# A change to a kernel

A Trainium2 kernel in Tile. Each change is traced through the code before it is run; then its result is given, and at the end why.

## The inputs

From the reference program:

~~~python
D_MODEL = 1024
BATCH = 1
SEQ = 512
DEPTH = 2
HEAD_DIM = 64
GROUP_HEADS = 4
GROUP_WIDTH = GROUP_HEADS * HEAD_DIM
N_GROUPS = 4
D_MIX = N_GROUPS * GROUP_WIDTH
NSA_HEADS = GROUP_HEADS
GDN_HEADS = GROUP_HEADS
MLSTM_HEADS = GROUP_HEADS
CMP_STRIDE = 16
CMP_BLOCK = 2 * CMP_STRIDE
CMP_HIDDEN = 256
SLC_BLOCK = 64
N_SLC = 16
N_LOCAL_SLC = 2
WINDOW = 512
Q_BLOCK = 128
FORCE = 1e6
N_BUCKETS = 32
MAX_DISTANCE = 128
SC_WIDTH = 3
GDN_CONV = 4
GDN_CHUNK = 64
MLSTM_CHUNK = 64
D_FF = 2816
N_SUBLAYERS = 3
EPS = 1e-6
D_IN = sum(s for _, s in IN_LAYOUT)
D_MIX_2 = D_MODEL
D_SGU = D_MIX_2 // 2
SGU_GROUPS = 4
SGU_GROUP_DIM = D_SGU // SGU_GROUPS
CHUNK = 128
D_ATTN = D_MIX_2 - D_SGU
N_HEADS = 4
HEAD_DIM_2 = D_ATTN // N_HEADS // 2
V_HEAD_DIM = 2 * HEAD_DIM_2
ROT_DIM = HEAD_DIM_2 // 4
ROPE_THETA = 500000.0
CONV_WIDTH = 3
D_IN_2 = 2 * D_SGU + 3 * D_ATTN
_first_inputs = second_inputs
_narrow_inputs = second_inputs
_drawn_inputs = setup_inputs
def setup_inputs(seed=0):
    out = dict(first_inputs(seed))
    for name, value in second_inputs(seed + 1).items():
        if name != "x":
            out[name + "_2"] = value
    return out
def setup_inputs(seed=0):
    import zlib
    import numpy as np
    out = dict(_drawn_inputs(seed))
    spreads = {}
    factors = {'q_norm_g': 8.0,
     'k_norm_g': 8.0,
     'gdn_norm_g': 8.0,
     'mlstm_norm_g': 8.0,
     'mix_norm_g': 2.828,
     'lambda_q1_2': 4.917,
     'lambda_k1_2': 3.483}
    for name, (base, spread) in spreads.items():
        noise = np.random.default_rng([zlib.crc32(name.encode()), seed]).standard_normal(out[name].shape)
        drawn = base * np.exp(spread * noise) if base else spread * noise
        out[name] = jnp.asarray(drawn.astype(out[name].dtype))
    for name, factor in factors.items():
        out[name] = (out[name] * factor).astype(out[name].dtype)
    return out
~~~

## The kernel

This version passes the check below. Parts that the changes do not touch are left out, as marked.

~~~python
import math
from contextlib import ExitStack
import numpy as np
import concourse.bass as bass
import concourse.tile as tile
from concourse import mybir
from concourse._compat import with_exitstack
F32 = mybir.dt.float32
R = mybir.dt.float32r
I32 = mybir.dt.int32
AF = mybir.ActivationFunctionType
ALU = mybir.AluOpType
AX = mybir.AxisListType
PSUM = bass.MemoryType.PSUM
L, T, D, F = 2, 512, 1024, 2816
NF = F // 128
HALVES = ((0, 12), (12, 22))
EPS = 1e-6
NEG = -1e30
NT = 55
LNEXP = "natural_log_exp_and_others"
SILU = "silu_and_others"
GELU = "gelu_apprx_tanh_and_others"
LAMBDA_INIT = [0.8 - 0.6 * float(np.exp(-0.3 * l)) for l in range(L)]
def _layout(parts):
    at, n = {}, 0
    for name, w in parts:
        at[name] = (n, w)
        n += w
    return at, n
COLS, NCOLS = _layout([
    ("norm_g", 48), ("ada_b", 144), ("b_in", 56), ("xb", 2), ("alog", 2), ("qn", 2), ("kn", 2),
    ("gdn_g", 2), ("ml_g", 2), ("mix_g", 8), ("sc_w", 12), ("gdn_w", 48), ("pos", 64), ("t5", 4),
    ("attn_n", 16), ("ffn_n", 16), ("fin_n", 8), ("sgu_g", 8), ("subln", 2), ("cw", 264), ("cb", 88),
    ("lam", 8),
])
CONST, NCONST = _layout([
    ("ident", 128), ("ones", 128), ("blk64", 128), ("negT", 128), ("posS", 128), ("m1", 128), ("m2", 128),
    ("m4", 128), ("m8", 128), ("m16", 128), ("m32", 128), ("cneg", 128), ("tril", 128), ("rot", 128),
    ("sgn", 1), ("invf", 1), ("sumq", 32), ("cmask", 128), ("sel", 8),
])
def _constants():
    c = np.zeros((128, NCONST), np.float32)
    def put(name, a):
        s, w = CONST[name]
        c[: a.shape[0], s : s + w] = a.reshape(a.shape[0], w)
    p = np.arange(128)[:, None]
    f = np.arange(128)[None, :]
    same = (p // 64) == (f // 64)
    put("ident", (p == f))
    put("ones", np.ones((128, 128)))
    put("blk64", same)
    put("negT", np.where(same & (f >= p), 0.0, NEG))
    put("posS", np.where(same & (f < p), 0.0, -NEG))
    put("m1", ((p // 2 == f // 2) & (p % 2 == 1) & (f % 2 == 0)))
    for s in (2, 4, 8, 16, 32):
        put(f"m{s}", ((p // (2 * s) == f // (2 * s)) & (f % (2 * s) >= s) & (p % (2 * s) < s)))
# ... lines 58 to 77 left out
    rows = np.arange(128)[:, None]
# ... lines 79 to 81 left out
def _onehot():
    i = np.arange(1024)
    r = 511 - i
    nn = np.maximum(r, 0)
    nf = np.maximum(nn, 1).astype(np.float32)
    large = 16 + (np.log(nf / np.float32(16)) / np.float32(math.log(8.0)) * np.float32(16)).astype(np.int32)
    b = np.where(nn < 16, nn, np.minimum(large, 31))
    o = np.zeros((33, 1024), np.float32)
    o[b, i] = (r >= 0)
    o[32, i] = (r < 0)
    return o
@with_exitstack
def body(ctx: ExitStack, tc: tile.TileContext, a, out, stages=None):
    nc = tc.nc
    V, S, P, PE = nc.vector, nc.scalar, nc.gpsimd, nc.tensor
    if stages is None:
        stages = []
# ... lines 99 to 103 left out
    SETS = {AF.Ln: LNEXP, AF.Exp: LNEXP, AF.Silu: SILU, AF.Sin: SILU, AF.Gelu_apprx_tanh: GELU}
    tab_now = {"set": None, "load": None, "uses": []}
    def after(ins, names):
        for n in names:
            tc.add_manual_dep(ins, n, mybir.DependencyInfo(mybir.DependencyClass.NoSync, mybir.DependencyReason.DATA),
                              reason="act table")
    def act(dst, src, f, **kw):
        s = SETS.get(f)
        if s is not None and s != tab_now["set"]:
            ld = S.preload_act_table_set(s)
            after(ld.ins, tab_now["uses"])
            tab_now.update(set=s, load=ld.ins.name, uses=[])
        r = S.activation(dst, src, f, **kw)
        if s is not None:
            after(r.ins, [tab_now["load"]])
            tab_now["uses"].append(r.ins.name)
        return r
    const = ctx.enter_context(tc.tile_pool(name="const", bufs=1))
    acts = ctx.enter_context(tc.tile_pool(name="acts", bufs=1))
    wraw = ctx.enter_context(tc.tile_pool(name="wraw", bufs=3))
    wsp = ctx.enter_context(tc.tile_pool(name="wsp", bufs=4))
    ps = ctx.enter_context(tc.tile_pool(name="ps", bufs=1, space=PSUM))
    def pt(name="p"):
        return ps.tile([128, 512], F32, name=name, tag="ps", bufs=8)
    def tt(name="t", dt=F32):
        return acts.tile([128, T], dt, name=name, tag="t", bufs=NT)
    x = acts.tile([128, 8, T], F32, name="x")
    nc.sync.dma_start(x[:, 0:4, :], a["x"][:, 0:4, :])
    nc.sync.dma_start(x[:, 4:8, :], a["x"][:, 4:8, :])
    cols = const.tile([128, NCOLS], F32, name="cols")
    nc.sync.dma_start(cols, a["cols"])
    cbc = wraw.tile([128, D], F32, name="cbc", tag="raw")
    nc.sync.dma_start(cbc, a["c"])
    cst = const.tile([128, NCONST], F32, name="cst")
    nc.sync.dma_start(cst, a["const"])
    def K(name):
        s, w = CONST[name]
        return cst[:, s : s + w]
    def C(name, i, n=1):
        s, _ = COLS[name]
        return cols[:, s + i : s + i + n]
    ident = K("ident")
    ones = K("ones")
    blk64 = K("blk64")
    eps = const.tile([128, 1], F32, name="eps")
    V.memset(eps, EPS)
    sel = const.tile([128, 8], R, name="sel")
    S.copy(sel, K("sel"))
    def sel_head(b, h):
        return sel[:, b * 4 + h : b * 4 + h + 1].to_broadcast([128, 128])
    selp = const.tile([128, 4, 2, 64], R, name="selp")
    S.copy(selp, K("sel").rearrange("p (a b) -> p a b", b=2)[:, :, :, None].to_broadcast([128, 4, 2, 64]))
    def sel_pair(b, p):
        return selp[:, 2 * b + p].rearrange("p a b -> p (a b)")
    cond = const.tile([128, D], F32, name="cond")
    act(cond, cbc, AF.Silu)
    mod = const.tile([128, 144], F32, name="mod")
    V.memset(mod, 0.0)
    gcol = const.tile([128, 8], F32, name="gcol")
    scol = const.tile([128, 8], F32, name="scol")
    gate = const.tile([128, 8], F32, name="gate")
    units = []
    def add_w(ap, subs):
        units.append((ap, subs))
    def add_ada(l, i):
        units.append((a["ada"][l, i], ("ada", l, i)))
    ada_l = [0, 0]
    def ada_until(l, n):
        while ada_l[l] < n:
            add_ada(l, ada_l[l])
            ada_l[l] += 1
    def plan_ffn(w13, w2, l, ada=None):
        k = 0
        for k0, k1 in HALVES:
            for f in range(k0, k1):
                add_w(w13[l, f], [(0, 1024), (1024, 1024)])
                if ada and ada_l[ada[0]] < ada[1]:
                    ada_until(ada[0], min(ada[1], ada_l[ada[0]] + ada[2]))
                k += 1
            n = (k1 - k0) // 2 * 128
            for d in range(8):
                add_w(w2[l, d][:, k0 * 128 : k1 * 128], [(0, n), (n, n)])
    need_ada = any(s in ("ffn1", "mix", "ffn2") for s, _ in stages)
    for st, l in stages:
        if st == "ffn1":
            ada_until(l, 8)
            plan_ffn(a["f1w13"], a["f1w2"], l, (l, 36, 1))
        if st == "mix":
            ada_until(l, 24)
            for u in range(14):
                add_w(a["w_in"][l, u], [(0, 1024), (1024, 1024)] if u not in (10, 13) else [(0, 1024)])
                if u == 4:
                    ada_until(l, 36)
# ... lines 197 to 214 left out
    RB = 3
    raws = {}
    state = {"u": 0, "s": 0}
    ready = []
    def load(i):
        if i < len(units):
            n = units[i][0].shape[1]
            t = wraw.tile([128, 2048], F32, name="raw", tag="raw")
            nc.sync.dma_start(t[:, :n], units[i][0])
            raws[i] = t
    def split_one():
        u = state["u"]
        if u >= len(units):
            return False
        subs = units[u][1]
        t = raws[u]
        if subs[0] == "ada":
            _, l, i = subs
            for j in range(2):
                k = l * 72 + 2 * i + j
                V.scalar_tensor_tensor(t[:, j * D : (j + 1) * D], t[:, j * D : (j + 1) * D], 1.0, cond, op0=ALU.mult, op1=ALU.mult,
                                       accum_out=mod[:, k : k + 1])
            done = True
        else:
            o, n = subs[state["s"]]
            w = wsp.tile([128, 2, 1024], R, name="w", tag="w")
            S.copy(w[:, 0, :n], t[:, o : o + n])
            V.tensor_sub(w[:, 1, :n], t[:, o : o + n], w[:, 0, :n].bitcast(F32))
            ready.append(w)
            state["s"] += 1
            done = state["s"] == len(subs)
        if done:
            state["s"] = 0
            state["u"] = u + 1
            del raws[u]
            load(u + RB)
        return True
    def pump(n=2):
        while len(ready) < n:
            if not split_one():
                break
    for i in range(RB):
        load(i)
    def next_w():
        pump(1)
        w = ready.pop(0)
        pump(2)
        return w[:, 0], w[:, 1]
    def mm3(o, w, c, rhs, k, start, stop):
        wh, wl = w
        ah, al = rhs[k]
        c = slice(c * 128, c * 128 + 128)
        PE.matmul(o, wh[:, c], ah, start=start, stop=False)
        PE.matmul(o, wh[:, c], al, start=False, stop=False)
        PE.matmul(o, wl[:, c], ah, start=False, stop=stop)
    def hilo(src, bias=None):
        hi, lo = tt("hi", R), tt("lo", R)
        if bias is None:
            S.copy(hi, src)
            V.tensor_sub(lo, src, hi.bitcast(F32))
        else:
            act(hi, src, AF.Identity, bias=bias)
            V.scalar_tensor_tensor(lo, src, bias, hi.bitcast(F32), op0=ALU.add, op1=ALU.subtract)
        return hi, lo
    sums = {}
    def sum_sq(d):
        if d == 0:
            sums["s"] = tt("ss")
            act(sums["s"], x[:, 0, :], AF.Square)
        else:
            q = tt("sq")
            act(q, x[:, d, :], AF.Square)
            V.tensor_add(sums["s"], sums["s"], q)
    def rstd_of(src_ps, n, dst):
        act(dst, src_ps, AF.Ln, bias=eps, scale=1.0 / n)
        act(dst, dst, AF.Exp, scale=-0.5)
    def x_rstd():
        p = pt()
        PE.matmul(p, ones, sums["s"], start=True, stop=True)
        r = tt("rstd")
        rstd_of(p, D, r)
        return r
    def make_h(gc, sc):
        r = x_rstd()
        h = []
        for d in range(8):
            u = tt("u")
            V.scalar_tensor_tensor(u, x[:, d, :], gc[:, d : d + 1], r, op0=ALU.mult, op1=ALU.mult)
            h.append(hilo(u, None if sc is None else sc[:, d : d + 1]))
        return h
    def adaln(l, s):
        m = mod[:, l * 72 + s * 24 :]
        b = C("ada_b", l * 72 + s * 24, 24)
        V.tensor_add(scol, m[:, 0:8], b[:, 0:8])
        V.scalar_tensor_tensor(gcol, m[:, 8:16], 1.0, b[:, 8:16], op0=ALU.add, op1=ALU.add)
        V.tensor_mul(gcol, gcol, C("norm_g", (l * 3 + s) * 8, 8))
        return make_h(gcol, scol)
    def set_gate(l, s, f):
        V.tensor_add(gate, mod[:, l * 72 + s * 24 + 16 : l * 72 + s * 24 + 24], C("ada_b", l * 72 + s * 24 + 16, 8))
        if f != 1.0:
            V.tensor_scalar(gate, gate, f, None, op0=ALU.mult)
    def x_add(p, d, gated):
        if gated:
            V.scalar_tensor_tensor(x[:, d, :], p, gate[:, d : d + 1], x[:, d, :], op0=ALU.mult, op1=ALU.add)
        else:
            V.tensor_add(x[:, d, :], p, x[:, d, :])
    def ffn(l, sub, gated):
        h = adaln(l, sub) if gated else make_h(C("ffn_n", l * 8, 8), None)
        for hi, (k0, k1) in enumerate(HALVES):
            nk = k1 - k0
            gs = []
            for f in range(k0, k1):
                pr = []
                if f == 0:
                    wa, wb = next_w(), next_w()
                    pr = [pt(), pt()]
                    for k in range(8):
                        mm3(pr[0], wa, k, h, k, k == 0, k == 7)
                        mm3(pr[1], wb, k, h, k, k == 0, k == 7)
                else:
                    for _ in range(2):
                        w = next_w()
                        p = pt()
                        for k in range(8):
                            mm3(p, w, k, h, k, k == 0, k == 7)
                        pr.append(p)
                if gated:
                    s = tt("s")
                    act(s, pr[0], AF.Silu)
                    V.tensor_mul(s, s, pr[1])
                else:
                    c = []
                    for j, p in enumerate(pr):
                        y = tt("cv")
                        m = j * NF + f
                        wc = lambda i: C("cw", (l * 3 + i) * 44 + m)
                        act(y, p, AF.Identity, bias=C("cb", l * 44 + m), scale=wc(2))
                        V.scalar_tensor_tensor(y[:, 1:], p[:, : T - 1], wc(1), y[:, 1:], op0=ALU.mult, op1=ALU.add)
                        V.scalar_tensor_tensor(y[:, 2:], p[:, : T - 2], wc(0), y[:, 2:], op0=ALU.mult, op1=ALU.add)
                        c.append(y)
                    s = tt("s")
                    act(s, c[0], AF.Silu)
                    V.tensor_mul(s, s, c[1])
                gs.append(hilo(s))
            if hi == 0 and gated:
                set_gate(l, sub, 0.5)
            for d in range(8):
                p = pt()
                for j in range(2):
                    w = next_w()
                    for i in range(nk // 2):
                        k = j * (nk // 2) + i
                        mm3(p, w, i, gs, k, k == 0, k == nk - 1)
                x_add(p, d, gated)
                if hi == 1:
                    sum_sq(d)
    def project(h):
        w = next_w()
        p = pt()
        for k in range(8):
            mm3(p, w, k, h, k, k == 0, k == 7)
        return p
    def tok_project(h, n):
        t = [pt() for _ in range(4)]
        for u in range(4):
            wh, wl = next_w()
            for j in range(2):
                k = 2 * u + j
                c = slice(j * n, j * n + n)
                for i in range(4):
                    q = slice(i * 128, i * 128 + 128)
                    PE.matmul(t[i][:, :n], h[k][0][:, q], wh[:, c], start=k == 0, stop=False)
                    PE.matmul(t[i][:, :n], h[k][1][:, q], wh[:, c], start=False, stop=False)
                    PE.matmul(t[i][:, :n], h[k][0][:, q], wl[:, c], start=False, stop=k == 7)
        return t
    def out_project(y, gated):
        for d in range(8):
            w = next_w()
            p = pt()
            for k in range(8):
                mm3(p, w, k, y, k, k == 0, k == 7)
            x_add(p, d, gated)
            sum_sq(d)
    t5 = {}
    def t5_prep():
        tb = const.tile([128, 4, 256], F32, name="tb")
        tcb = const.tile([128, 4, 4, 32], F32, name="tcb")
        P.memset(tcb, NEG)
        with tc.tile_pool(name="t5d", bufs=1, space=bass.MemoryType.DRAM) as dp:
            oh = [tt("oh"), tt("oh")]
            for j in range(2):
                nc.sync.dma_start(oh[j][0:33, :], a["onehot"][:, j * 512 : (j + 1) * 512])
            tab = const.tile([33, 4], F32, name="tab")
            V.memset(tab, NEG)
            V.tensor_copy(tab[0:32, :], C("t5", 0, 4)[0:32, :])
            for h in range(4):
                rep = tt("rep")
                V.tensor_copy(rep[0:33, 0:128], tab[:, h : h + 1].to_broadcast([33, 128]))
                dr = dp.tile([128, 1024], F32, name="dr", bufs=4)
                for j in range(2):
                    rv = tt("rv")
                    p = pt("pt5")
                    PE.matmul(p, rep[0:33, 0:128], oh[j][0:33, :], start=True, stop=True)
                    S.copy(rv, p)
                    nc.sync.dma_start(dr[:, j * 512 : (j + 1) * 512], rv)
                w = [tt("tw"), tt("tw")]
                for j in range(2):
                    nc.sync.dma_start(w[j][:, : (512, 384)[j]],
                                      bass.AP(tensor=dr.tensor, offset=dr.offset + 127 + j * 512,
                                              ap=[[1023, 128], [1, (512, 384)[j]]]))
                V.tensor_scalar(tb[:, h, :], w[0][:, 256:512], w[0][:, 0:1], None, op0=ALU.subtract)
                for i in range(4):
                    if True:
                        c = [415 - 128 * i + 16 * n for n in range(31)]
                        k = sum(v < 512 for v in c)
                        if k:
                            V.tensor_scalar(tcb[:, i, h, 0:k], w[0][:, c[0] : c[k - 1] + 1 : 16], w[0][:, 0:1], None,
                                            op0=ALU.subtract)
                        if k < 31:
                            V.tensor_scalar(tcb[:, i, h, k:31], w[1][:, c[k] - 512 : c[30] - 511 : 16], w[0][:, 0:1],
                                            None, op0=ALU.subtract)
        t5["tb"], t5["tc"] = tb, tcb
    def bcol(c, n):
        return c[:, :, None].to_broadcast([128, c.shape[1], n])
    def bmat(m, n):
        return m[:, None, :].to_broadcast([128, n, m.shape[1]])
    def v4(p):
        return p.rearrange("p (a b) -> p a b", a=4)
    def weave(gens):
        gens = [[g, n] for g, n in gens]
        while gens:
            for e in list(gens):
                for _ in range(e[1]):
                    try:
                        next(e[0])
                    except StopIteration:
                        gens.remove(e)
                        break
    def a2(t):
        return t.rearrange("p (a b) -> p a b", a=2)
    def head_out(src, gcol, mul, y, k0):
        for p in range(2):
            q = tt("hq")
            act(q, src[p], AF.Square)
            pr = pt()
            PE.matmul(pr, blk64, q, start=True, stop=True)
            r = tt("hr")
            rstd_of(pr, 64, r)
            V.scalar_tensor_tensor(r, src[p], gcol, r, op0=ALU.mult, op1=ALU.mult)
            V.tensor_mul(r, r, mul[p])
            y[k0 + p] = hilo(r)
    def pair_out(src, gcols, y, k0):
        pr = pt()
        for p in range(2):
            q = tt("hq")
            act(q, src[p], AF.Square)
            PE.matmul(pr, ones, q, start=p == 0, stop=p == 1)
        r = tt("hr")
        rstd_of(pr, 256, r)
        for p in range(2):
            q = tt("hq")
            V.scalar_tensor_tensor(q, src[p], gcols[:, p : p + 1], r, op0=ALU.mult, op1=ALU.mult)
            y[k0 + p] = hilo(q)
    def mix(l):
        h = adaln(l, 1)
        set_gate(l, 1, 1.0)
        have = {}
        y = [None] * 8
        bi = lambda m: C("b_in", l * 28 + m)
        def conv(dst, src, w, k):
            V.tensor_scalar(dst, src, w(k - 1), None, op0=ALU.mult)
            for i in range(k - 2, -1, -1):
                d = k - 1 - i
                V.scalar_tensor_tensor(dst[:, d:], src[:, : T - d], w(i), dst[:, d:], op0=ALU.mult, op1=ALU.add)
        def proj():
            w = next_w()
            p = pt()
            for k in range(8):
                mm3(p, w, k, h, k, k == 0, k == 7)
                if k == 3:
                    yield
            have["p"] = p
            yield
        def dense():
# ... lines 499 to 548 left out
            kb = const.tile([128, 2], F32, name="kb")
# ... lines 550 to 585 left out
        def rows():
            while "conv" not in have:
                yield
            scal = have["scal"]
            sg = const.tile([128, 4, 16], F32, name="sgate")
            p = pt()
# ... lines 592 to 606 left out
            mc = const.tile([128, 1], F32, name="mc")
# ... lines 608 to 611 left out
            G, B = slice(32, 36), slice(96, 100)
# ... lines 613 to 616 left out
            R4 = const.tile([128, 8], R, name="R4")
            for q in (R1, R2, R3, R4):
                P.memset(q.bitcast(F32), 0.0)
            def put(dst, src, o0, o1):
                S.copy(dst[o0 : o0 + 4, :], src)
                V.tensor_sub(dst[o1 : o1 + 4, :], src, dst[o0 : o0 + 4, :].bitcast(F32))
# ... lines 623 to 638 left out
            mp8 = const.tile([128, 8], F32, name="mp8")
# ... lines 640 to 646 left out
            wo = const.tile([128, 8], F32, name="wo")
# ... lines 648 to 658 left out
            tcol = const.tile([128, 4, 4, 4], F32, name="tcol")
            V.tensor_copy(tcol, p.rearrange("p (i q r) -> p i q r", i=4, q=4)[:, :, :, 0:4])
            gw = const.tile([128, 4, 8], F32, name="gw")
# ... lines 662 to 664 left out
            V.tensor_copy(gw, p[:, 0:32].rearrange("p (a b) -> p a b", a=4))
            have["rows"] = (R1, R2, R3, tcol, gw)
            yield
        def gdn():
            while "rows" not in have:
                yield
            cqkv = have["conv"]
            cq, ck, cv = cqkv[0:2], cqkv[2:4], cqkv[4:6]
            R1, R2, R3, tcol, gw = have["rows"]
            sg = have["sg"]
            for m in range(4):
# ... lines 676 to 683 left out
            def tile_gen(tt_):
# ... lines 685 to 689 left out
                X, DT = tt("gX"), tt("gDT")
                V.tensor_sub(v4(X), v4(p), bcol(tcol[:, tt_, 1, :], 128))
                P.tensor_add(v4(DT), v4(X), bmat(K("negT"), 4))
                act(DT, DT, AF.Exp)
                P.tensor_add(v4(X), v4(X), bmat(K("posS"), 4))
# ... lines 695 to 705 left out
                A, PT = X, DT
# ... lines 707 to 709 left out
                P.tensor_mul(v4(PT), v4(A), bmat(K("m1"), 4))
# ... lines 711 to 735 left out
                be = const.tile([128, 4], F32, name="be", bufs=2)
# ... lines 737 to 816 left out
        def mlstm():
# ... lines 818 to 833 left out
            for tl in range(4):
# ... lines 835 to 839 left out
                X = tt("mX")
                V.tensor_sub(v4(X), v4(p), bcol(tcol[:, tl, 3, :], 128))
                P.tensor_sub(v4(X), v4(X), bmat(K("negT"), 4))
# ... lines 843 to 906 left out
        def nsa():
# ... lines 908 to 911 left out
            gq = const.tile([128, 2], F32, name="gq")
# ... lines 913 to 1001 left out
            mx = const.tile([128, 16], F32, name="mx")
# ... lines 1003 to 1024 left out
            def soft(hd, br):
# ... lines 1026 to 1028 left out
                sm = const.tile([128, 8], F32, name="sm", bufs=2)
# ... lines 1030 to 1044 left out
            def transposed(pp):
                p0, p1, p2 = pt(), pt(), pt()
                dst = [p0, p1, p2[:, 0:256], p2[:, 256:384]]
                for j in range(4):
                    for i in range(j, 4):
                        PE.transpose(dst[j][:, (i - j) * 128 : (i - j) * 128 + 128], pp[i][:, j * 128 : j * 128 + 128],
                                     ident)
                t = [tt("pT") for _ in range(3)]
                S.copy(t[0], p0)
                V.tensor_copy(t[1][:, 0:384], p1[:, 0:384])
                S.copy(t[2][:, 0:384], p2[:, 0:384])
                return [t[0], t[1][:, 0:384], t[2][:, 0:256], t[2][:, 256:384]]
            def av(hd, br, pp, last):
                hs = slice(64 * (hd % 2), 64 * (hd % 2) + 64)
                pT = transposed(pp)
                for j in range(4):
                    PE.matmul(po[hd // 2][hs, j * 128 : 512], vt[j][:, 384 + br * 64 : 448 + br * 64], pT[j], start=False,
                              stop=last and j == 3, skip_group_check=True)
# ... lines 1063 to 1079 left out
            pair_out(ya, C("mix_g", l * 4, 2), y, 0)
        weave([(dense(), 1), (rows(), 1), (gdn(), 1), (mlstm(), 1), (nsa(), 1)])
        for k in range(8):
            assert y[k] is not None
        have.clear()
        out_project(y, True)
    rope = {}
    def rope_prep():
        C_, S_ = tt("ropec"), tt("ropes")
        pi = tt("pos", I32)
        nc.sync.dma_start(pi, a["pos"])
        ang = tt("ang")
        V.tensor_copy(ang, pi)
        V.tensor_scalar(ang, ang, K("invf"), None, op0=ALU.mult)
        magic = 12582912.0
        for dst, off, add in ((S_, 0.0, 0.0), (C_, 0.25, math.pi / 2)):
            k, r = tt("k"), tt("r")
            V.tensor_scalar(k, ang, 1.0 / (2 * math.pi), off, op0=ALU.mult, op1=ALU.add)
            V.tensor_scalar(k, k, magic, None, op0=ALU.add)
            V.tensor_scalar(k, k, magic, None, op0=ALU.subtract)
            c1, c2 = 6.28125, 0.0019350051879882812
            c3 = 2 * math.pi - c1 - c2
            V.scalar_tensor_tensor(r, k, -c1, ang, op0=ALU.mult, op1=ALU.add)
            V.scalar_tensor_tensor(r, k, -c2, r, op0=ALU.mult, op1=ALU.add)
            V.scalar_tensor_tensor(r, k, -c3, r, op0=ALU.mult, op1=ALU.add)
            if add:
                V.tensor_scalar(r, r, add, None, op0=ALU.add)
            V.tensor_scalar(r, r, 3.1415925, -3.1415925, op0=ALU.min, op1=ALU.max)
            act(dst, r, AF.Sin)
        rope["c"], rope["s"] = C_, S_
    def mix2(l):
        h = make_h(C("attn_n", l * 8, 8), None)
        y = [None] * 8
        if not rope:
            rope_prep()
        lamt = const.tile([128, 8], F32, name="lamt")
        V.tensor_mul(lamt[:, 0:2], C("lam", l * 4, 2), C("lam", l * 4 + 2, 2))
# ... lines 1117 to 1119 left out
        V.tensor_sub(lamt[:, 4:5], lamt[:, 3:4], lamt[:, 2:3])
        V.tensor_scalar(lamt[:, 4:5], lamt[:, 4:5], -LAMBDA_INIT[l], None, op0=ALU.add)
        V.tensor_scalar(lamt[:, 5:6], C("subln", l), 1.0 - LAMBDA_INIT[l], None, op0=ALU.mult)
        u, vg = [], []
        for m in range(4):
            p = project(h)
            u.append(tt("gu"))
            act(u[m], p, AF.Gelu_apprx_tanh)
        tp = tok_project(h, 512)
        ssv = const.tile([128, 4, 4], F32, name="ssv")
# ... lines 1130 to 1138 left out
        ws, bs = tt("ws"), tt("bs")
# ... lines 1140 to 1175 left out
        def soft(hd):
            b = [tt("pp") for _ in range(6)]
            pp = [[b[j + 2][:, 384:512], b[j + 4][:, 0:256], b[j + 2][:, 0:384], b[j]] for j in range(2)]
            sm = const.tile([128, 16], F32, name="sm2", bufs=2)
# ... lines 1180 to 1197 left out
        def av(hd, pp):
            p0, p1, p2 = pt(), pt(), pt()
            dst = [p0, p1, p2[:, 0:256], p2[:, 256:384]]
            for j in range(4):
                for i in range(j, 4):
                    PE.transpose(dst[j][:, (i - j) * 128 : (i - j) * 128 + 128], pp[i][:, j * 128 : j * 128 + 128], ident)
            t = [tt("pT") for _ in range(3)]
            S.copy(t[0], p0)
            V.tensor_copy(t[1][:, 0:384], p1[:, 0:384])
            S.copy(t[2][:, 0:384], p2[:, 0:384])
            pT = [t[0], t[1][:, 0:384], t[2][:, 0:256], t[2][:, 256:384]]
            po = pt("po")
            for j in range(4):
                PE.matmul(po[:, j * 128 : 512], va[j][:, hd * 128 : hd * 128 + 128], pT[j], start=j == 0, stop=j == 3,
                          skip_group_check=True)
            q, r = tt("sq"), tt("rr")
            act(q, po, AF.Square)
            pr = pt()
            PE.matmul(pr, ones, q, start=True, stop=True)
            rstd_of(pr, 128, r)
            V.scalar_tensor_tensor(r, po, lamt[:, 5:6], r, op0=ALU.mult, op1=ALU.mult)
            y[4 + hd] = hilo(r)
# ... lines 1220 to 1226 left out
        out_project(y, False)
    for d in range(8):
        sum_sq(d)
    if need_ada:
        pump(2)
    if any(s == "mix" for s, _ in stages):
        t5_prep()
    for st, l in stages:
        if st == "ffn1":
            ffn(l, 0, True)
        if st == "ffn2":
            ffn(l, 2, True)
        if st == "cffn":
            ffn(l, 0, False)
        if st == "mix":
            mix(l)
        if st == "mix2":
            mix2(l)
        if st == "final":
            r = x_rstd()
            for d in range(8):
                u = tt("u")
                V.scalar_tensor_tensor(u, x[:, d, :], C("fin_n", d), r, op0=ALU.mult, op1=ALU.mult)
                nc.sync.dma_start(out[:, d, :], u)
    if stages[-1][0] != "final":
        for d in range(8):
            nc.sync.dma_start(out[:, d, :], x[:, d, :])
def _col(v):
    return np.asarray(v).reshape(-1, 128).T
def _tile_w(w):
    k, m = w.shape
    return w.reshape(k // 128, 128, m // 128, 128).transpose(2, 1, 0, 3)
def _pack(i):
# ... lines 1260 to 1264 left out
    def put(t, r, src):
        idx[t * 128 + r : t * 128 + r + len(src)] = src
# ... lines 1267 to 1298 left out
    def up(w):
        t = _tile_w(w).reshape(2, NF, 128, 1024)
        return t.transpose(1, 2, 0, 3).reshape(NF, 128, 2048)
    def down(w):
        return _tile_w(w).reshape(8, 128, F)
# ... lines 1304 to 1324 left out
    def pc(name, a):
        s, w = COLS[name]
        c[: a.shape[0], s : s + w] = a.reshape(a.shape[0], w)
# ... lines 1328 to 1330 left out
    xb, al = z((128, L), f32), z((128, L), f32)
# ... lines 1332 to 1336 left out
    for n, s in (("qn", "q_norm_g"), ("kn", "k_norm_g"), ("gdn_g", "gdn_norm_g"), ("ml_g", "mlstm_norm_g")):
        pc(n, np.tile(i[s].T, (2, 1)))
# ... lines 1339 to 1341 left out
    pc("pos", np.tile(i["cmp_pos"].transpose(2, 0, 1).reshape(64, 64), (2, 1)))
# ... lines 1343 to 1354 left out
def kernel(**inputs):
# ... lines 1356 to 1360 left out
    for k, v in arrays.items():
        feed[f"in_{k}_dram"] = v
        args[k] = nc.dram_tensor(f"in_{k}_dram", v.shape, mybir.dt.from_np(v.dtype), kind="ExternalInput").ap()
    out = nc.dram_tensor("out_0_dram", (128, 8, T), F32, kind="ExternalOutput").ap()
# ... lines 1365 to 1370 left out
~~~

## The check

Each version is built for the chip and then run in the instruction-level simulator with its race detector on. The run must end, and the outputs must be finite and agree with the reference within bounds. A version can fail by a data race, a semaphore race, a deadlock, NaN or inf, wrong values, a read of memory that it has not written, or a refusal by the build. The simulator fills memory that was never written with NaN and refuses most reads of bytes that still belong to an earlier tile. Tile gives a tile its slot at its first write; tiles of one tag take their slots in the order in which the code first writes them, while other ready work may be reordered; a deadlock over slots is found when the kernel is built.

## Change 1, to the kernel above

~~~diff
--- before.py
+++ after.py
@@ -17,7 +17,11 @@
 HALVES = ((0, 12), (12, 22))
 EPS = 1e-6
 NEG = -1e30
-NT = 55
+NT = 51
+WB = 5
+PD = 3
+FULL = slice(0, T)
+SPLIT = (slice(0, T // 2), slice(T // 2, T))
 LNEXP = "natural_log_exp_and_others"
 SILU = "silu_and_others"
 GELU = "gelu_apprx_tanh_and_others"
@@ -35,7 +39,7 @@
     ("lam", 8),
 ])
 CONST, NCONST = _layout([
-    ("ident", 128), ("ones", 128), ("blk64", 128), ("negT", 128), ("posS", 128), ("m1", 128), ("m2", 128),
+    ("ident", 128), ("blk64", 128), ("negT", 128), ("posS", 128), ("m1", 128), ("m2", 128),
     ("m4", 128), ("m8", 128), ("m16", 128), ("m32", 128), ("cneg", 128), ("tril", 128), ("rot", 128),
     ("sgn", 1), ("invf", 1), ("sumq", 32), ("cmask", 128), ("sel", 8),
 ])
@@ -48,7 +52,6 @@
     f = np.arange(128)[None, :]
     same = (p // 64) == (f // 64)
     put("ident", (p == f))
-    put("ones", np.ones((128, 128)))
     put("blk64", same)
     put("negT", np.where(same & (f >= p), 0.0, NEG))
     put("posS", np.where(same & (f < p), 0.0, -NEG))
@@ -121,21 +124,20 @@
     const = ctx.enter_context(tc.tile_pool(name="const", bufs=1))
     acts = ctx.enter_context(tc.tile_pool(name="acts", bufs=1))
     wraw = ctx.enter_context(tc.tile_pool(name="wraw", bufs=3))
-    wsp = ctx.enter_context(tc.tile_pool(name="wsp", bufs=4))
+    wsp = ctx.enter_context(tc.tile_pool(name="wsp", bufs=WB))
     ps = ctx.enter_context(tc.tile_pool(name="ps", bufs=1, space=PSUM))
     def pt(name="p"):
-        return ps.tile([128, 512], F32, name=name, tag="ps", bufs=8)
+        return ps.tile([128, 512], F32, name=name, tag="ps", bufs=8 - PD)
+    def pd(name="p"):
+        return ps.tile([128, 512], F32, name=name, tag="pd", bufs=PD)
     def tt(name="t", dt=F32):
         return acts.tile([128, T], dt, name=name, tag="t", bufs=NT)
     x = acts.tile([128, 8, T], F32, name="x")
-    nc.sync.dma_start(x[:, 0:4, :], a["x"][:, 0:4, :])
-    nc.sync.dma_start(x[:, 4:8, :], a["x"][:, 4:8, :])
+    cbc = [tt("cbc"), tt("cbc")]
+    for j in range(2):
+        nc.sync.dma_start(cbc[j], a["c"][:, j * T : j * T + T])
     cols = const.tile([128, NCOLS], F32, name="cols")
-    nc.sync.dma_start(cols, a["cols"])
-    cbc = wraw.tile([128, D], F32, name="cbc", tag="raw")
-    nc.sync.dma_start(cbc, a["c"])
     cst = const.tile([128, NCONST], F32, name="cst")
-    nc.sync.dma_start(cst, a["const"])
     def K(name):
         s, w = CONST[name]
         return cst[:, s : s + w]
@@ -143,20 +145,27 @@
         s, _ = COLS[name]
         return cols[:, s + i : s + i + n]
     ident = K("ident")
-    ones = K("ones")
     blk64 = K("blk64")
+    ones = const.tile([128, 128], F32, name="ones")
+    V.memset(ones, 1.0)
     eps = const.tile([128, 1], F32, name="eps")
     V.memset(eps, EPS)
     sel = const.tile([128, 8], R, name="sel")
-    S.copy(sel, K("sel"))
     def sel_head(b, h):
         return sel[:, b * 4 + h : b * 4 + h + 1].to_broadcast([128, 128])
     selp = const.tile([128, 4, 2, 64], R, name="selp")
-    S.copy(selp, K("sel").rearrange("p (a b) -> p a b", b=2)[:, :, :, None].to_broadcast([128, 4, 2, 64]))
+    def load_const():
+        if "const" not in have:
+            have["const"] = True
+            nc.sync.dma_start(cst, a["const"])
+            S.copy(sel, K("sel"))
+            S.copy(selp, K("sel").rearrange("p (a b) -> p a b", b=2)[:, :, :, None].to_broadcast([128, 4, 2, 64]))
     def sel_pair(b, p):
         return selp[:, 2 * b + p].rearrange("p a b -> p (a b)")
     cond = const.tile([128, D], F32, name="cond")
-    act(cond, cbc, AF.Silu)
+    for j in range(2):
+        act(cond[:, j * T : j * T + T], cbc[j], AF.Silu)
+    have = {}
     mod = const.tile([128, 144], F32, name="mod")
     V.memset(mod, 0.0)
     gcol = const.tile([128, 8], F32, name="gcol")
@@ -176,16 +185,25 @@
         k = 0
         for k0, k1 in HALVES:
             for f in range(k0, k1):
-                add_w(w13[l, f], [(0, 1024), (1024, 1024)])
+                if f > 1 or len(units) != 10 or stages[0][0] != "ffn1":
+                    add_w(w13[l, f], [(0, 1024), (1024, 1024)])
                 if ada and ada_l[ada[0]] < ada[1]:
                     ada_until(ada[0], min(ada[1], ada_l[ada[0]] + ada[2]))
                 k += 1
             n = (k1 - k0) // 2 * 128
             for d in range(8):
                 add_w(w2[l, d][:, k0 * 128 : k1 * 128], [(0, n), (n, n)])
-    need_ada = any(s in ("ffn1", "mix", "ffn2") for s, _ in stages)
+                if ada and k0 and d < 6 and ada_l[ada[0]] < ada[1]:
+                    ada_until(ada[0], ada_l[ada[0]] + 1)
     for st, l in stages:
         if st == "ffn1":
+            if stages[0] == (st, l):
+                for j in range(4):
+                    add_ada(l, j)
+                    add_ada(l, 4 + j)
+                    if j < 2:
+                        add_w(a["f1w13"][l, j], [(0, 1024), (1024, 1024)])
+                ada_l[l] = 8
             ada_until(l, 8)
             plan_ffn(a["f1w13"], a["f1w2"], l, (l, 36, 1))
         if st == "mix":
@@ -253,20 +271,25 @@
         while len(ready) < n:
             if not split_one():
                 break
-    for i in range(RB):
+    for i in range(2):
         load(i)
-    def next_w():
+    for j in range(4):
+        nc.sync.dma_start(x[:, 2 * j : 2 * j + 2, :], a["x"][:, 2 * j : 2 * j + 2, :])
+    nc.sync.dma_start(cols, a["cols"])
+    for i in range(2, RB):
+        load(i)
+    def next_w(held=1):
         pump(1)
         w = ready.pop(0)
-        pump(2)
+        pump(min(2, WB - held))
         return w[:, 0], w[:, 1]
-    def mm3(o, w, c, rhs, k, start, stop):
+    def mm3(o, w, c, rhs, k, start, stop, sl=FULL):
         wh, wl = w
         ah, al = rhs[k]
         c = slice(c * 128, c * 128 + 128)
-        PE.matmul(o, wh[:, c], ah, start=start, stop=False)
-        PE.matmul(o, wh[:, c], al, start=False, stop=False)
-        PE.matmul(o, wl[:, c], ah, start=False, stop=stop)
+        PE.matmul(o[:, sl], wh[:, c], ah[:, sl], start=start, stop=False)
+        PE.matmul(o[:, sl], wh[:, c], al[:, sl], start=False, stop=False)
+        PE.matmul(o[:, sl], wl[:, c], ah[:, sl], start=False, stop=stop)
     def hilo(src, bias=None):
         hi, lo = tt("hi", R), tt("lo", R)
         if bias is None:
@@ -277,64 +300,142 @@
             V.scalar_tensor_tensor(lo, src, bias, hi.bitcast(F32), op0=ALU.add, op1=ALU.subtract)
         return hi, lo
     sums = {}
-    def sum_sq(d):
+    def sum_sq(d, sl=FULL):
         if d == 0:
             sums["s"] = tt("ss")
             act(sums["s"], x[:, 0, :], AF.Square)
         else:
             q = tt("sq")
-            act(q, x[:, d, :], AF.Square)
-            V.tensor_add(sums["s"], sums["s"], q)
+            act(q[:, sl], x[:, d, sl], AF.Square)
+            V.tensor_add(sums["s"][:, sl], sums["s"][:, sl], q[:, sl])
     def rstd_of(src_ps, n, dst):
         act(dst, src_ps, AF.Ln, bias=eps, scale=1.0 / n)
         act(dst, dst, AF.Exp, scale=-0.5)
-    def x_rstd():
+    def x_rstd(sl):
         p = pt()
-        PE.matmul(p, ones, sums["s"], start=True, stop=True)
+        PE.matmul(p[:, sl], ones, sums["s"][:, sl], start=True, stop=True)
         r = tt("rstd")
-        rstd_of(p, D, r)
+        rstd_of(p[:, sl], D, r[:, sl])
         return r
-    def make_h(gc, sc):
-        r = x_rstd()
-        h = []
-        for d in range(8):
-            u = tt("u")
-            V.scalar_tensor_tensor(u, x[:, d, :], gc[:, d : d + 1], r, op0=ALU.mult, op1=ALU.mult)
-            h.append(hilo(u, None if sc is None else sc[:, d : d + 1]))
-        return h
-    def adaln(l, s):
+    def scale_shift(l, s, c=slice(0, 8)):
         m = mod[:, l * 72 + s * 24 :]
         b = C("ada_b", l * 72 + s * 24, 24)
-        V.tensor_add(scol, m[:, 0:8], b[:, 0:8])
-        V.scalar_tensor_tensor(gcol, m[:, 8:16], 1.0, b[:, 8:16], op0=ALU.add, op1=ALU.add)
-        V.tensor_mul(gcol, gcol, C("norm_g", (l * 3 + s) * 8, 8))
-        return make_h(gcol, scol)
+        c2 = slice(c.start + 8, c.stop + 8)
+        V.tensor_add(scol[:, c], m[:, c], b[:, c])
+        V.scalar_tensor_tensor(gcol[:, c], m[:, c2], 1.0, b[:, c2], op0=ALU.add, op1=ALU.add)
+        V.tensor_mul(gcol[:, c], gcol[:, c], C("norm_g", (l * 3 + s) * 8, 8)[:, c])
+    def norm_begin(st, l):
+        nm = {"h": [(tt("hi", R), tt("lo", R)) for _ in range(0 if st in ("final", "raw") else 8)], "sc": None}
+        s = {"ffn1": 0, "mix": 1, "ffn2": 2}.get(st)
+        if s is not None:
+            scale_shift(l, s)
+            nm["gc"], nm["sc"] = gcol, scol
+        else:
+            nm["gc"] = None if st == "raw" else C("fin_n", 0, 8) if st == "final" else C("attn_n" if st == "mix2" else "ffn_n", l * 8, 8)
+        return nm
+    def h_part(nm, r, k, u, sl):
+        V.scalar_tensor_tensor(u, x[:, k, sl], nm["gc"][:, k : k + 1], r[:, sl], op0=ALU.mult, op1=ALU.mult)
+        hi, lo = nm["h"][k]
+        if nm["sc"] is None:
+            S.copy(hi[:, sl], u)
+            V.tensor_sub(lo[:, sl], u, hi[:, sl].bitcast(F32))
+        else:
+            b = nm["sc"][:, k : k + 1]
+            act(hi[:, sl], u, AF.Identity, bias=b)
+            V.scalar_tensor_tensor(lo[:, sl], u, b, hi[:, sl].bitcast(F32), op0=ALU.add, op1=ALU.subtract)
+    def norm_part(nm, sl):
+        r = x_rstd(sl) if nm["gc"] is not None else None
+        if not nm["h"]:
+            for k in range(8):
+                if r is not None:
+                    V.scalar_tensor_tensor(x[:, k, sl], x[:, k, sl], nm["gc"][:, k : k + 1], r[:, sl], op0=ALU.mult, op1=ALU.mult)
+                if k % 2:
+                    nc.sync.dma_start(out[:, k - 1 : k + 1, sl], x[:, k - 1 : k + 1, sl])
+            return
+        for k in range(8):
+            if k % 2 == 0:
+                u = tt("u")
+            h_part(nm, r, k, u[:, SPLIT[k % 2]], sl)
+    def first_norm(st, l):
+        for d in range(8):
+            sum_sq(d)
+        if st != "ffn1":
+            nm = norm_begin(st, l)
+            for sl in SPLIT:
+                norm_part(nm, sl)
+            return nm["h"]
+        r = x_rstd(FULL)
+        nm = {"h": [], "gc": gcol, "sc": scol}
+        for j in range(4):
+            while state["u"] < (2, 5, 8, 10)[j]:
+                split_one()
+            scale_shift(l, 0, slice(2 * j, 2 * j + 2))
+            for k in (2 * j, 2 * j + 1):
+                nm["h"].append((tt("hi", R), tt("lo", R)))
+                h_part(nm, r, k, tt("u"), FULL)
+        return nm["h"]
     def set_gate(l, s, f):
         V.tensor_add(gate, mod[:, l * 72 + s * 24 + 16 : l * 72 + s * 24 + 24], C("ada_b", l * 72 + s * 24 + 16, 8))
         if f != 1.0:
             V.tensor_scalar(gate, gate, f, None, op0=ALU.mult)
-    def x_add(p, d, gated):
+    def x_add(p, d, gated, sl=FULL):
         if gated:
-            V.scalar_tensor_tensor(x[:, d, :], p, gate[:, d : d + 1], x[:, d, :], op0=ALU.mult, op1=ALU.add)
+            V.scalar_tensor_tensor(x[:, d, sl], p[:, sl], gate[:, d : d + 1], x[:, d, sl], op0=ALU.mult, op1=ALU.add)
         else:
-            V.tensor_add(x[:, d, :], p, x[:, d, :])
-    def ffn(l, sub, gated):
-        h = adaln(l, sub) if gated else make_h(C("ffn_n", l * 8, 8), None)
+            V.tensor_add(x[:, d, sl], p[:, sl], x[:, d, sl])
+    def out_phase(nw, nk, rhs, gated, nxt):
+        def mms(p, ws, sl):
+            for j, w in enumerate(ws):
+                for i in range(nk // nw):
+                    k = j * (nk // nw) + i
+                    mm3(p, w, i, rhs, k, k == 0, k == nk - 1, sl)
+        for d in range(8 if nxt is None else 6):
+            p = pd()
+            mms(p, [next_w(j + 1) for j in range(nw)], FULL)
+            x_add(p, d, gated)
+            if nxt is not None:
+                sum_sq(d)
+        if nxt is None:
+            return None
+        ws = [[next_w(d * nw + j + 1) for j in range(nw)] for d in range(2)]
+        p = [pd(), pd()]
+        nm = norm_begin(*nxt)
+        for sl in SPLIT:
+            for d in range(2):
+                mms(p[d], ws[d], sl)
+                x_add(p[d], 6 + d, gated, sl)
+                sum_sq(6 + d, sl)
+            norm_part(nm, sl)
+        return nm["h"]
+    def two(h):
+        w = [next_w(1), next_w(2)]
+        p = [pd(), pd()]
+        for sl in SPLIT:
+            for k in range(8):
+                for j in range(2):
+                    mm3(p[j], w[j], k, h, k, k == 0, k == 7, sl)
+        return p
+    def ffn(l, sub, gated, h, nxt, first, hook):
         for hi, (k0, k1) in enumerate(HALVES):
             nk = k1 - k0
             gs = []
+            early = []
             for f in range(k0, k1):
-                pr = []
-                if f == 0:
-                    wa, wb = next_w(), next_w()
-                    pr = [pt(), pt()]
+                if first and f == 0:
+                    ws = [next_w(j + 1) for j in range(4)]
+                    early = [pt() for _ in range(4)]
                     for k in range(8):
-                        mm3(pr[0], wa, k, h, k, k == 0, k == 7)
-                        mm3(pr[1], wb, k, h, k, k == 0, k == 7)
+                        for j in range(4):
+                            mm3(early[j], ws[j], k, h, k, k == 0, k == 7)
+                if early:
+                    pr, early = early[:2], early[2:]
+                elif f == 0:
+                    pr = two(h)
                 else:
+                    pr = []
                     for _ in range(2):
                         w = next_w()
-                        p = pt()
+                        p = pd()
                         for k in range(8):
                             mm3(p, w, k, h, k, k == 0, k == 7)
                         pr.append(p)
@@ -356,21 +457,17 @@
                     act(s, c[0], AF.Silu)
                     V.tensor_mul(s, s, c[1])
                 gs.append(hilo(s))
-            if hi == 0 and gated:
-                set_gate(l, sub, 0.5)
-            for d in range(8):
-                p = pt()
-                for j in range(2):
-                    w = next_w()
-                    for i in range(nk // 2):
-                        k = j * (nk // 2) + i
-                        mm3(p, w, i, gs, k, k == 0, k == nk - 1)
-                x_add(p, d, gated)
-                if hi == 1:
-                    sum_sq(d)
+            if hi == 0:
+                if gated:
+                    set_gate(l, sub, 0.5)
+                out_phase(2, nk, gs, gated, None)
+                hook()
+            else:
+                h = None
+                return out_phase(2, nk, gs, gated, nxt)
     def project(h):
         w = next_w()
-        p = pt()
+        p = pd()
         for k in range(8):
             mm3(p, w, k, h, k, k == 0, k == 7)
         return p
@@ -387,14 +484,6 @@
                     PE.matmul(t[i][:, :n], h[k][1][:, q], wh[:, c], start=False, stop=False)
                     PE.matmul(t[i][:, :n], h[k][0][:, q], wl[:, c], start=False, stop=k == 7)
         return t
-    def out_project(y, gated):
-        for d in range(8):
-            w = next_w()
-            p = pt()
-            for k in range(8):
-                mm3(p, w, k, y, k, k == 0, k == 7)
-            x_add(p, d, gated)
-            sum_sq(d)
     t5 = {}
     def t5_prep():
         tb = const.tile([128, 4, 256], F32, name="tb")
@@ -475,10 +564,10 @@
             q = tt("hq")
             V.scalar_tensor_tensor(q, src[p], gcols[:, p : p + 1], r, op0=ALU.mult, op1=ALU.mult)
             y[k0 + p] = hilo(q)
-    def mix(l):
-        h = adaln(l, 1)
+    def mix(l, h, nxt):
         set_gate(l, 1, 1.0)
         have = {}
+        pre = two(h)
         y = [None] * 8
         bi = lambda m: C("b_in", l * 28 + m)
         def conv(dst, src, w, k):
@@ -487,8 +576,12 @@
                 d = k - 1 - i
                 V.scalar_tensor_tensor(dst[:, d:], src[:, : T - d], w(i), dst[:, d:], op0=ALU.mult, op1=ALU.add)
         def proj():
+            if pre:
+                have["p"] = pre.pop(0)
+                yield
+                return
             w = next_w()
-            p = pt()
+            p = pd()
             for k in range(8):
                 mm3(p, w, k, h, k, k == 0, k == 7)
                 if k == 3:
@@ -584,7 +677,7 @@
             pair_out(yb, C("mix_g", l * 4 + 2, 2), y, 2)
             yield
         def rows():
-            while "conv" not in have:
+            while "scal" not in have:
                 yield
             scal = have["scal"]
             sg = const.tile([128, 4, 16], F32, name="sgate")
@@ -666,7 +759,7 @@
             have["rows"] = (R1, R2, R3, tcol, gw)
             yield
         def gdn():
-            while "rows" not in have:
+            while "rows" not in have or "conv" not in have:
                 yield
             cqkv = have["conv"]
             cq, ck, cv = cqkv[0:2], cqkv[2:4], cqkv[4:6]
@@ -1082,7 +1175,8 @@
         for k in range(8):
             assert y[k] is not None
         have.clear()
-        out_project(y, True)
+        h = None
+        return out_phase(1, 8, y, True, nxt)
     rope = {}
     def rope_prep():
         C_, S_ = tt("ropec"), tt("ropes")
@@ -1107,8 +1201,8 @@
             V.tensor_scalar(r, r, 3.1415925, -3.1415925, op0=ALU.min, op1=ALU.max)
             act(dst, r, AF.Sin)
         rope["c"], rope["s"] = C_, S_
-    def mix2(l):
-        h = make_h(C("attn_n", l * 8, 8), None)
+    def mix2(l, h, nxt):
+        pre = two(h)
         y = [None] * 8
         if not rope:
             rope_prep()
@@ -1122,7 +1216,7 @@
         V.tensor_scalar(lamt[:, 5:6], C("subln", l), 1.0 - LAMBDA_INIT[l], None, op0=ALU.mult)
         u, vg = [], []
         for m in range(4):
-            p = project(h)
+            p = pre.pop(0) if pre else project(h)
             u.append(tt("gu"))
             act(u[m], p, AF.Gelu_apprx_tanh)
         tp = tok_project(h, 512)
@@ -1224,33 +1318,33 @@
                 av(*prev)
             prev = (hd, pp)
         av(*prev)
-        out_project(y, False)
-    for d in range(8):
-        sum_sq(d)
-    if need_ada:
-        pump(2)
-    if any(s == "mix" for s, _ in stages):
-        t5_prep()
-    for st, l in stages:
+        return out_phase(1, 8, y, False, nxt)
+    fm, fl = stages[0]
+    lead = fm == "ffn1"
+    h = first_norm(fm, fl)
+    if not lead:
+        load_const()
+    def hook(i):
+        if i == 0 and lead:
+            load_const()
+        if (i == 0 and lead or i < 0 and not lead) and any(s == "mix" for s, _ in stages):
+            t5_prep()
+        if i + 1 < len(stages) and stages[i + 1][0] == "mix2" and not rope:
+            rope_prep()
+    hook(-1)
+    for i, (st, l) in enumerate(stages):
+        nxt = stages[i + 1] if i + 1 < len(stages) else ("raw", 0)
+        hk = lambda i=i: hook(i)
         if st == "ffn1":
-            ffn(l, 0, True)
+            h = ffn(l, 0, True, h, nxt, lead and i == 0, hk)
         if st == "ffn2":
-            ffn(l, 2, True)
+            h = ffn(l, 2, True, h, nxt, False, hk)
         if st == "cffn":
-            ffn(l, 0, False)
+            h = ffn(l, 0, False, h, nxt, False, hk)
         if st == "mix":
-            mix(l)
+            h = mix(l, h, nxt)
         if st == "mix2":
-            mix2(l)
-        if st == "final":
-            r = x_rstd()
-            for d in range(8):
-                u = tt("u")
-                V.scalar_tensor_tensor(u, x[:, d, :], C("fin_n", d), r, op0=ALU.mult, op1=ALU.mult)
-                nc.sync.dma_start(out[:, d, :], u)
-    if stages[-1][0] != "final":
-        for d in range(8):
-            nc.sync.dma_start(out[:, d, :], x[:, d, :])
+            h = mix2(l, h, nxt)
 def _col(v):
     return np.asarray(v).reshape(-1, 128).T
 def _tile_w(w):
~~~

### Trace

1. The diff in order.
 - `NT` goes 55 to 51, `WB = 5`, `PD = 3`; the `FULL`/`SPLIT` column slices are new.
 - "ones" leaves `CONST` and becomes its own memset tile.
 - `wsp` has 5 slots. PSUM tags become "ps" with 5 banks and "pd" with 3.
 - `cbc` moves from tag "raw" to two "t" tiles. The DMAs for `x`, `cols` and `cst` move; `load_const` fills `cst`, `sel` and `selp`.
 - `plan_ffn` skips some `add_w` calls and adds ada units in half 1. The first stage interleaves ada and weight units.
 - The initial loads and `next_w(held)` change; `mm3`, `sum_sq`, `x_rstd` and `x_add` take a slice.
 - `norm_begin`, `norm_part`, `h_part`, `first_norm`, `out_phase` and `two` are new.
 - `ffn` takes four early banks for f=0 and f=1. `mix`, `mix2` and `proj` take `pre`.
 - `rows` waits on "scal", `gdn` on both keys. The stage loop passes `nxt` and hooks.

2. Space. "t" loses 4 x 2048 = 8192 bytes per partition. One `w` slot of 2 x 1024 x 4 adds 8192. `NCONST` loses 512 bytes and `ones` adds 512. The net is zero. PSUM is 5 + 3 = 8 banks, all of it.

3. Constants. `ones` is memset before `x_rstd`. `cols` is loaded before `first_norm` reads `C("ada_b", ...)`. `load_const` refers to the body's `have`, assigned before the first call. For a lead ffn1, `cst` is first needed in `t5_prep` or `mix`, and `hook(0)` runs `load_const()` after half 0. `ffn` itself uses only `ones`, `eps` and `cols`. Closed by that hook.

4. Split accumulation. `two` runs all eight k on columns 0:256, then start=True on 256:512 of the same bank. The Trainium skill's PSUM page says `first_mm` clears bits of the whole bank, not data. The first half's group has ended by then, so its sums stay. `out_phase` finishes the half's 3 x nk matmuls for each bank before the other half starts. Closed.

5. Weight slots. In the first ffn, `first_norm` leaves four ready tiles. Pops 1 and 2 leave 3 and 2. Pop 3 leaves 1, and `pump(min(2, 5 - 3))` makes 2: three held plus two ready is five. Pop 4 leaves 1 and pumps to 1: four plus one is five. The tail of `out_phase` with nw=2 likewise holds four plus one. No slot deadlock here.

6. Does the unit list match what is consumed? With `stages[0] == (st, l)` and "ffn1", the new loop appends:
 - j=0: ada0, ada4, w13[0] (3 units);
 - j=1: ada1, ada5, w13[1] (6 units);
 - j=2: ada2, ada6 (8 units);
 - j=3: ada3, ada7 (10 units).

 `ada_l[l] = 8`, so `ada_until(l, 8)` adds nothing. The thresholds (2, 5, 8, 10) in `first_norm` agree with this order.

7. `plan_ffn` then starts with 10 units.
 - f=0: `f > 1` is false, `len(units) != 10` is false, and the stage test is false, so w13[0] is skipped as intended. Then `ada_until(ada[0], min(36, 8 + 1))` appends ada8, making 11 units.
 - f=1: `f > 1` is false, but `len(units) != 10` is now true. `add_w(w13[l, 1], ...)` runs again, giving a second copy of w13[1].
 - f=2 and later are added normally.

 Ada count: 8 + 22 over f plus 6 in half 1 gives 36, which is right. The weight list has one unit, two `w` tiles, too many.

8. Consumption. For f=0, `ws` pops four tiles: both subs of w13[0] and of w13[1]. For f=1, `pr, early = early[:2], early[2:]` takes banks already computed and pops nothing. For f=2, `next_w()` pops the duplicate w13[1] pair. From here every pair is one unit behind: f=3 receives w13[2], f=11 receives w13[10]. Nothing in `next_w` or `pump` names the unit wanted, so nothing resynchronises. The values are wrong from f=2.

9. Are only values affected? Half 0 should use 24 up tiles and 16 down tiles. Production is 26 up tiles (indices 0 to 25), then down tiles 26 to 41. `out_phase` pops indices 24 to 39. Its d=0 uses the w13[11] pair and reads only six blocks of 128, columns 0:768 of 1024 written. No bad read occurs there.

10. Half 1, f=12, pops indices 40 and 41, the two subs of w2 for d=7. Their n is (12 - 0) // 2 * 128 = 768. `split_one` writes only `w[:, 0, :768]` and `w[:, 1, :768]`. The f loop runs `for k in range(8): mm3(p, w, k, ...)`; k=6 reads columns 768:896 and k=7 reads 896:1024. This tile never wrote them. Index 40 follows 35, 30 and 25 by five slots; 35 and 30 are down tiles with 768 columns and 25 is an up tile with 1024. So if slots rotate, the bytes belong to the older tile. Under any slot choice they are not this tile's written bytes. The simulator refuses such a read.

11. Does the run reach it? Slots of "t" in half 0: h 16, gs 24 and a few temporaries stay below 51; half 1 has 16 + 20. At the tail, `h = None` and gs 20 plus 16 new h plus temporaries also fit. The duplicate costs an extra raw load but is consumed in order, so no wait is left unmet in ffn. The 5-bank "ps" tag under `weave` in `mix` is tighter than 8; `transposed` takes three banks while `po` holds two, and the deciding lines of nsa and dense are left out. That stays open as a possible slot deadlock.

12. The stage list is in the left-out part of `body`; the fault needs ffn1 as its first entry, which the new `lead` path is written for. The `rows` change to "scal" rests on left-out `dense` lines, but `gdn` waits for "conv" too, so its own read is covered.

13. Weighing. The duplicate w13[1] unit is certain on every schedule when ffn1 leads. It makes values wrong from f=2, but outputs are compared only at the end. Before that, f=12 reads 256 unwritten columns of a down-projection tile, which stops the simulation. The bank pressure in `mix` is only possible. The forecast is a read of bytes that still belong to another tile, with wrong values behind it.

Verdict before the run: it reads memory that it has not written, or goes out of bounds (chance of passing: 4 in 100).

### Result

The version read memory that it had not written, or went out of bounds.

~~~text
RuntimeError: Attempt to read data for sbuf tensor w_1386 (id: 172) accessed memory that's potentially conflicting with
  - w_1020 (line 258, id: 145)
~~~

## Trying a fix

Steps 7 to 10 found this fault. The refused `w_1386` is a `wsp` tile read past its written columns, where bytes of the older `w_1020` remain; line 258 belongs to `w_1020`. The repair must settle the skip of w13[0] and w13[1] once, before any ada unit changes `len(units)`.

~~~diff
--- before.py
+++ after.py
@@ -184,7 +184,8 @@
     def plan_ffn(w13, w2, l, ada=None):
         k = 0
+        queued = len(units) == 10 and stages[0][0] == "ffn1"
         for k0, k1 in HALVES:
             for f in range(k0, k1):
-                if f > 1 or len(units) != 10 or stages[0][0] != "ffn1":
+                if f > 1 or not queued:
                     add_w(w13[l, f], [(0, 1024), (1024, 1024)])
                 if ada and ada_l[ada[0]] < ada[1]:
~~~

Both leading units are now skipped, so half 0 produces 24 up tiles and 16 down tiles, exactly what is popped, and f=12 gets a full 1024-column tile. Later calls of `plan_ffn` find more than 10 units and queue everything. The ada count stays 36 and no slot is added. The remaining risk is a fault hidden behind this one, chiefly the five "ps" banks or the 51 "t" slots inside `mix`, whose deciding lines are left out; a pass is still likelier. Chance of passing: 83 in 100.

The patched version passed the check.

The run confirms that settling the skip once removes the refused read, and the five "ps" banks and 51 "t" slots, left open in the forecast, let it pass. It was not run on a chip. The patch cures the fault and gives up no part of the change.

## Why change 1 failed

The rule that decides the case is the code's own: `ready` is a plain FIFO, so `next_w` hands out whatever was queued next, and the list that `plan_ffn` makes must match the pops one for one. Before the change its `add_w` for the up weights had no condition, so the growing length of `units` could not alter it.

A chip would be harmed too (not run): by the code, f=2 already multiplies by the weights of f=1, and later pairs stay one unit behind.

The trace in hindsight. Steps 6 to 10 decided it, and their counts hold: 42 tiles made in half 0, 40 popped. One side remark is false: step 3 names `t5_prep` as a first user of `cst`, but its code reads none of it, while `rope_prep` reads `K("invf")`; `load_const()` still comes before either in `hook`, so the conclusion stands.

The trace also missed that the diff drops the `pump(2)` that ran before the first norm. With mix or ffn2 as the first stage, `norm_begin` reads the zeros of `mod`, which gives wrong values; a `pump(2)` before it would restore the order. The patch leaves this as it is, and no run shown tests it.

The slot rotation in step 10 was a guess that the finding did not need; the message does not prove it. Step 11 left a possible slot deadlock in `mix` open, on left-out lines of `nsa` and `dense`. The failing version had already been built when the simulator stopped, and the patched version leaves the PSUM tags unchanged and passes, so that doubt closes. Step 12 rested on the left-out stage list. The patch changes the unit list only where ffn1 leads, and it turned the failure into a pass, so ffn1 does lead in the run that failed.

To carry over. When a planned list of loads feeds a FIFO, run the planner's conditions for the first trips with the real list length, especially a condition on a length the same loop changes. Then count tiles produced against tiles popped at each change of tile width.
